# A change to a kernel

A Trainium2 kernel in Tile. Each change is traced through the code before it is run; then its result is given, and at the end why.

## The inputs

From the reference program:

~~~python
D_MODEL = 1024
BATCH = 1
SEQ = 512
DEPTH = 2
GRID_W = 64
CTX_LEN = 256
N_MIXERS = 4
MIX_CONV = 0
MIX_POOL = 1
MIX_MLA = 2
MIX_CHUNK = 3
BRANCH = D_MODEL
EPS = 1e-6
CONV_WIDTH = 31
POOL_WINDOWS = (2, 4, 8, 16)
POOL_GROUP = BRANCH // len(POOL_WINDOWS)
MLA_HEADS = D_MODEL // 128
MLA_NOPE = 128
MLA_ROPE = 64
MLA_V = 128
MLA_Q_RANK = 3 * D_MODEL // 8
MLA_KV_RANK = D_MODEL // 4
MLA_KVC = MLA_KV_RANK + MLA_ROPE
MLA_SCALE = (MLA_NOPE + MLA_ROPE) ** -0.5
ROPE_THETA = 10000.0
Q_BLOCK = 128
CHUNK = 128
CHUNK_GROUPS = 8
CHUNK_GC = BRANCH // CHUNK_GROUPS
DEPTH_2 = 1
SB_HEADS = 16
SB_HEAD_DIM = 64
SB_WIDTH = SB_HEADS * SB_HEAD_DIM
RET_HEADS = 4
RET_QK_DIM = 256
RET_V_DIM = 2 * RET_QK_DIM
RET_QK_WIDTH = RET_HEADS * RET_QK_DIM
RET_V_WIDTH = RET_HEADS * RET_V_DIM
N_BRANCH = 2
BLOCK = 128
D_FF = -(-8 * D_MODEL // (3 * 256)) * 256
ROPE_BASE = 10000.0
N_MOD = 6
IN_WIDTH = 3 * SB_WIDTH + 2 * RET_QK_WIDTH + 2 * RET_V_WIDTH + N_BRANCH * D_MODEL
def setup_inputs(seed=0):
    out = dict(first_inputs(seed))
    for name, value in second_inputs(seed + 1).items():
        if name != "x":
            out[name + "_2"] = value
    return out
def setup_inputs(seed=0):
    import zlib
    import numpy as np
    out = dict(_drawn_inputs(seed))
    spreads = {}
    factors = {'norm_g': 3.2,
     'b_mod': 5.792,
     'cv_db': 8.0,
     'cv_ln_g': 7.122,
     'cv_ln_b': 8.0,
     'pl_scale': 5.311,
     'g_norm1_2': 13.561,
     'b_branch_2': 62.926,
     'g_norm2_2': 13.07,
     'g_final_2': 8.145}
    for name, (base, spread) in spreads.items():
        noise = np.random.default_rng([zlib.crc32(name.encode()), seed]).standard_normal(out[name].shape)
        drawn = base * np.exp(spread * noise) if base else spread * noise
        out[name] = jnp.asarray(drawn.astype(out[name].dtype))
    for name, factor in factors.items():
        out[name] = (out[name] * factor).astype(out[name].dtype)
    return out
~~~

## The kernel

This version passes the check below.

~~~python
from contextlib import ExitStack
import numpy as np
import concourse.bass as bass
from concourse import mybir
from concourse._compat import with_exitstack
F32 = mybir.dt.float32
F32R = mybir.dt.float32r
AF = mybir.ActivationFunctionType
ALU = mybir.AluOpType
P = 128
T = 512
D = 1024
KC = D // P
DFF = 2816
NF = DFF // P
TAPS = 31
HALO = TAPS // 2
EPS = 1e-6
WINDOWS = (2, 4, 8, 16)
RET_HEADS = 4
BIG = -float(2.0 ** 100)
WIDE = T + 2 * 16
GB = 8
VEC = {}
_n = 0
for _name, _w in (
    ("norm_g0", 8), ("norm_g1", 8), ("b_mod0", 24), ("b_mod1", 24), ("dw", 8 * TAPS), ("db", 8), ("dwe", 256), ("dbe", 8),
    ("ln_g", 8), ("ln_b", 8), ("pl_scale", 8), ("b_ada", 48), ("g1", 8), ("g2", 8), ("gf", 8),
    ("b_br", 16),
):
    VEC[_name] = _n
    _n += _w
NVEC = _n
def of(name, pairs):
    return [(name, k, m) for k, m in pairs]
def blocks_m_major(ms, ks):
    return [(k, m) for m in ms for k in ks]
def blocks_k_major(ms, ks):
    return [(k, m) for k in ks for m in ms]
K8 = range(KC)
CV_FIRST = [0, 8, 1, 9, 2, 10]
CV_REST = [m for i in range(3, 8) for m in (i, 8 + i)] + list(range(16, 24))
TAIL = blocks_k_major(range(6), K8) + blocks_m_major((6, 7), K8)
GRP = [(k, 2 * g + m) for g in range(4) for m in range(2) for k in (2 * g, 2 * g + 1)]
SBQ, SBK, SBV, RQ, RK, RV, RG, BRS, BRR = 0, 8, 16, 24, 32, 40, 56, 72, 80
def wide(base, n=4):
    return [(k, base + i) for k in K8 for i in range(n)]
SB_ORDER = "q0 k0 q1 k1 v0 q2 k2 q3 k3 v1 q4 k4 q5 k5 v2 q6 k6 q7 k7 v3".split()
def in2(name, i):
    if name == "v":
        return wide(SBV + 2 * i, 2)
    if name in "qk":
        return blocks_m_major(((SBQ if name == "q" else SBK) + i,), K8)
    if name == "rqk":
        return blocks_m_major((RQ + 2 * i, RQ + 2 * i + 1, RK + 2 * i, RK + 2 * i + 1), K8)
    if name == "rv":
        return wide(RV + 4 * i)
    if name == "rg":
        return blocks_m_major(range(RG + 4 * i, RG + 4 * i + 4), K8)
    return blocks_m_major(range(BRS, BRS + 16), K8)
BLOCKS = of("cv_w_in", blocks_k_major(CV_FIRST, K8) + blocks_m_major(CV_REST, K8)) + of("cv_w_out", TAIL)
BLOCKS += of("pl_w_in", blocks_m_major(range(16), K8)) + of("pl_w_grp", GRP) + of("pl_w_out", TAIL)
for _w in SB_ORDER:
    BLOCKS += of("w_in_2", in2(_w[0], int(_w[1:])))
for _h in range(RET_HEADS):
    if _h == 0:
        BLOCKS += of("w_in_2", in2("rqk", 0) + in2("rg", 0) + in2("rv", 0))
        BLOCKS += of("w_proj_sb_2", blocks_m_major(K8, K8))
    else:
        BLOCKS += of("w_in_2", in2("rv", _h) + in2("rg", _h))
    BLOCKS += of("w_in_2", in2("rqk", _h + 1) if _h + 1 < RET_HEADS else in2("br", 0))
    BLOCKS += of("w_proj_ret_2", blocks_m_major(K8, range(4 * _h, 4 * _h + 4)))
BLOCKS += of("w_out_2", TAIL)
for _i in range(NF):
    BLOCKS += of("w_ffn_in_2", blocks_m_major((_i, NF + _i), K8))
BLOCKS += of("w_ffn_out_2", blocks_m_major(range(8), range(NF)))
LEAD = 2
@with_exitstack
def body(ctx: ExitStack, tc, ap, out):
    nc = tc.nc
    PS = bass.MemoryType.PSUM
    const = ctx.enter_context(tc.tile_pool(name="const", bufs=1))
    wst = ctx.enter_context(tc.tile_pool(name="wst", bufs=4))
    wsp = ctx.enter_context(tc.tile_pool(name="wsp", bufs=3))
    hp = ctx.enter_context(tc.tile_pool(name="hp", bufs=16))
    tiny = ctx.enter_context(tc.tile_pool(name="tiny", bufs=4))
    psm = ctx.enter_context(tc.tile_pool(name="psm", bufs=2, space=PS))
    psr = ctx.enter_context(tc.tile_pool(name="psr", bufs=2, space=PS))
    uid = [0]
    def nm(p):
        uid[0] += 1
        return f"{p}{uid[0]}"
    class Phase:
        def __init__(self, name, bufs):
            self.stack, self.name = ExitStack(), name
            self.pool = {}
            for t, n in bufs.items():
                kw = {"space": PS} if t in "zd" else {}
                self.pool[t] = self.stack.enter_context(tc.tile_pool(name=f"{name}_{t}", bufs=n, reuse_waits="tile", **kw))
        def close(self):
            self.stack.close()
    phase = [Phase("A", {"y": 5, "e": 9, "p": 3, "dg": 4, "v": 2, "c": 9, "a": 22, "g": 2, "z": 2, "d": 2})]
    def at(tag="a", dt=F32, n=T):
        return phase[0].pool[tag].tile([P, n], dt, tag=tag, name=nm(tag))
    def ht():
        return hp.tile([P, T], F32R, tag="h", name=nm("h"))
    def pm():
        return psm.tile([P, T], F32, tag="m", name=nm("m"))
    def pz():
        return at("z")
    def pr():
        return psr.tile([P, T], F32, tag="r", name=nm("r"))
    def f(x):
        return x.bitcast(F32)
    mm = nc.tensor.matmul
    V, A, G = nc.vector, nc.scalar, nc.gpsimd
    HALF = (slice(0, 64), slice(64, 128))
    vec = const.tile([P, NVEC], F32, name="vec")
    ident = const.tile([P, P], F32, name="ident")
    x = []
    with tc.high_priority(offset=10000):
        for k in range(KC):
            t = const.tile([P, T], F32, name=nm("x"))
            nc.sync.dma_start(out=t, in_=ap["xt"][k])
            x.append(t)
        nc.sync.dma_start(out=ident, in_=ap["cst"][:, 0:P])
        nc.sync.dma_start(out=vec, in_=ap["vec"])
    def vc(name, i, n=1):
        return vec[:, VEC[name] + i:VEC[name] + i + n]
    def silu_c(name):
        t = const.tile([P, D], F32, tag="cb", name=nm("cb"))
        nc.sync.dma_start(out=t, in_=ap[name].broadcast_to((P, D)))
        A.activation(out=t, in_=t, func=AF.Silu)
        return t
    with tc.high_priority(offset=10000):
        cb = [silu_c("c")]
    cst = at()
    nc.scalar.dma_start(out=cst, in_=ap["cst"])
    cstr = const.tile([P, 4 * P], F32R, name="cstr")
    V.tensor_copy(out=cstr, in_=cst)
    identr, tri, upper, mask = (cstr[:, i * P:(i + 1) * P] for i in range(4))
    ones1 = const.tile([P, 1], F32, name="ones1")
    V.memset(ones1, 1.0)
    avg = const.tile([P, P], F32, name="avg")
    V.memset(avg, 1.0 / P)
    halfn = const.tile([P, 4], F32, name="halfn")
    V.memset(halfn, -0.5)
    mod = const.tile([P, 96], F32, name="mod")
    b1 = const.tile([P, 32], F32, name="b1")
    V.tensor_scalar(out=b1[:, 0:8], in0=vc("b_mod0", 8, 8), scalar1=1.0, scalar2=None, op0=ALU.add)
    V.tensor_scalar(out=b1[:, 8:16], in0=vc("b_mod1", 8, 8), scalar1=1.0, scalar2=None, op0=ALU.add)
    V.tensor_scalar(out=b1[:, 16:24], in0=vc("b_ada", 8, 8), scalar1=1.0, scalar2=None, op0=ALU.add)
    V.tensor_scalar(out=b1[:, 24:32], in0=vc("b_ada", 32, 8), scalar1=1.0, scalar2=None, op0=ALU.add)
    def bias_of(j):
        if j < 24:
            return b1[:, j - 8:j - 7] if 8 <= j < 16 else vc("b_mod0", j)
        if j < 48:
            j -= 24
            return b1[:, j:j + 1] if 8 <= j < 16 else vc("b_mod1", j)
        j -= 48
        if 8 <= j < 16:
            return b1[:, j + 8:j + 9]
        if 32 <= j < 40:
            return b1[:, j - 8:j - 7]
        return vc("b_ada", j)
    done, pace = [0], [0]
    def gemv():
        i = done[0]
        if i >= 96:
            return
        done[0] += 1
        if i == 48:
            cb.append(silu_c("c_2"))
        j = MOD_ORDER[i]
        with tc.high_priority(offset=3000):
            t = at("g", F32, D) if "g" in phase[0].pool else wst.tile([P, D], F32, tag="w", name=nm("gw"))
            nc.sync.dma_start(out=t, in_=ap["wmod"][j])
        V.tensor_tensor_reduce(
            out=t, in0=t, in1=cb[-1], scale=1.0, scalar=bias_of(j),
            op0=ALU.mult, op1=ALU.add, accum_out=mod[:, j:j + 1])
    def need(n):
        while done[0] < n:
            gemv()
    at_block, loaded, groups = [0], [0], {}
    def group(g):
        while loaded[0] <= min(g + LEAD, len(BLOCKS) // GB - 1):
            n = loaded[0]
            loaded[0] += 1
            for _ in range(pace[0]):
                gemv()
            w = wst.tile([P, GB * P], F32, tag="w", name=nm("w"))
            with tc.high_priority(offset=3000):
                nc.sync.dma_start(out=w, in_=ap["weights"][n])
            hi = wsp.tile([P, GB * P], F32R, tag="hi", name=nm("whi"))
            lo = wsp.tile([P, GB * P], F32R, tag="lo", name=nm("wlo"))
            A.copy(out=hi, in_=w)
            V.tensor_sub(out=lo, in0=w, in1=f(hi))
            groups[n] = hi, lo
        return groups[g]
    def block(i, n=1):
        g, r = divmod(at_block[0] + i, GB)
        hi, lo = group(g)
        return hi[:, r * P:(r + n) * P], lo[:, r * P:(r + n) * P]
    def mm3(o, l, r, first, last):
        mm(o, l[0], r[0], start=first, stop=False)
        mm(o, l[0], r[1], start=False, stop=False)
        mm(o, l[1], r[0], start=False, stop=last)
    def cols(hl, a, b):
        return hl[0][:, a:b], hl[1][:, a:b]
    turn = [0]
    def acc():
        turn[0] += 1
        return pm() if turn[0] % 2 else pz()
    def lin(src, ms, kn, evac, halves=False, acc=acc):
        if not halves:
            for m in ms:
                o = acc()
                for k in range(kn):
                    mm3(o, block(0), src[k], k == 0, k == kn - 1)
                    at_block[0] += 1
                evac(m, o, 0, T)
            return
        for a in (0, T // 2):
            b = a + T // 2
            for i, m in enumerate(ms):
                o = acc()
                for k in range(kn):
                    mm3(o[:, a:b], block(i * kn + k), cols(src[k], a, b), k == 0, k == kn - 1)
                evac(m, o, a, b)
        at_block[0] += len(ms) * kn
    def lin_k(src, ms, kn, evac):
        os = [pm() if i < 2 else at("d") if i > 3 and "d" in phase[0].pool else pz() for i in range(len(ms))]
        for k in range(kn):
            s = src(k) if callable(src) else src[k]
            for i in range(len(ms)):
                mm3(os[i], block(0), s, k == 0, k == kn - 1)
                at_block[0] += 1
        for i, m in enumerate(ms):
            evac(m, os[i], 0, T)
    def split(src, scale=None, into=None, tag="a"):
        hi, lo = into or (at(tag, F32R), at(tag, F32R))
        if scale is None:
            A.copy(out=hi, in_=src)
            V.tensor_sub(out=lo, in0=src, in1=f(hi))
        else:
            A.mul(out=hi, in_=src, mul=scale)
            V.scalar_tensor_tensor(out=lo, in0=src, scalar=scale, in1=f(hi), op0=ALU.mult, op1=ALU.subtract)
        return hi, lo
    def split_in(t, a=0, b=T, into=None, eng=None, n=T, tag="a"):
        hi, lo = into or (at(tag, F32R, n), at(tag, F32R, n))
        V.tensor_copy(out=hi[:, a:b], in_=t[:, a:b])
        (eng or V).tensor_tensor(out=lo[:, a:b], in0=t[:, a:b], in1=f(hi[:, a:b]), op=ALU.subtract)
        return hi, lo
    class Stat:
        def __init__(self, eng):
            self.n, self.acc, self.eng = 0, None, eng
        def add(self, t):
            self.n += 1
            if self.n == 1:
                self.acc = t
                return
            n = self.acc
            self.eng.tensor_tensor(out=n, in0=self.acc, in1=t, op=ALU.add)
    def colsum(ps, c0, tiles, a, b):
        for j in range(a // P, b // P):
            for i, t in enumerate(tiles):
                mm(ps[:, c0 + j:c0 + j + 1], t[:, j * P:(j + 1) * P], ones1, start=i == 0, stop=i == len(tiles) - 1)
    def bcast(ps, r, a, b):
        for j in range(a // P, b // P):
            mm(ps[:, j * P:(j + 1) * P], r[:, j:j + 1].to_broadcast([P, P]), ident, start=True, stop=True)
    def rsqrt_mean(sq, n, a, b, rb, meanwhile=None):
        j0, j1 = a // P, b // P
        c = pr()
        colsum(c, 0, sq, a, b)
        v = tiny.tile([P, 4], F32, tag="v", name=nm("v"))
        V.tensor_scalar(out=v[:, j0:j1], in0=c[:, j0:j1], scalar1=1.0 / n, scalar2=EPS, op0=ALU.mult, op1=ALU.add)
        r = tiny.tile([P, 4], F32, tag="r", name=nm("r"))
        G.tensor_tensor(out=r[:, j0:j1], in0=v[:, j0:j1], in1=halfn[:, j0:j1], op=ALU.pow)
        if meanwhile:
            next(meanwhile)
        bcast(rb, r, a, b)
    class Norm:
        def __init__(self, gcol, shcol, tag, eng=G, n=5):
            self.g, self.sh, self.tag = gcol, shcol, tag
            self.sum, self.n = Stat(eng), n
            self.tail = {}
            self.h = {}
        def chunk(self, m, a, b):
            if m < self.n:
                t = at(self.tag)
                A.activation(out=t, in_=x[m], func=AF.Square)
                self.sum.add(t)
                return
            if m not in self.tail:
                self.tail[m] = at(self.tag)
            A.activation(out=self.tail[m][:, a:b], in_=x[m][:, a:b], func=AF.Square)
        def stat(self, a, b):
            self.rb = pr()
            rsqrt_mean([self.sum.acc, *self.tail.values()], D, a, b, self.rb)
        def finish(self, a, b):
            self.stat(a, b)
            for k in range(KC):
                self.make(k, a, b)
        def make(self, k, a, b, pool=False):
            if k not in self.h:
                self.h[k] = (ht(), ht())
            hi, lo = self.h[k]
            t = at(self.tag)[:, a:b]
            V.scalar_tensor_tensor(out=t, in0=x[k][:, a:b], scalar=self.g(k), in1=self.rb[:, a:b], op0=ALU.mult, op1=ALU.mult)
            A.activation(out=hi[:, a:b], in_=t, func=AF.Identity, bias=self.sh(k))
            if pool:
                A.activation(out=t, in_=t, func=AF.Identity, bias=self.sh(k))
                G.tensor_tensor(out=lo[:, a:b], in0=t, in1=f(hi[:, a:b]), op=ALU.subtract)
            else:
                V.scalar_tensor_tensor(out=lo[:, a:b], in0=t, scalar=self.sh(k), in1=f(hi[:, a:b]), op0=ALU.add, op1=ALU.subtract)
    geff = const.tile([P, 32], F32, name="geff")
    def make_geff(i, gname, sccol, k0=0, n=8):
        V.tensor_tensor(out=geff[:, 8 * i + k0:8 * i + k0 + n], in0=vc(gname, k0, n), in1=mod[:, sccol + k0:sccol + k0 + n], op=ALU.mult)
    n0 = Norm(lambda k: geff[:, k:k + 1], lambda k: mod[:, k:k + 1], "c")
    sq = []
    for k in range(KC):
        t = at("c")
        A.activation(out=t, in_=x[k], func=AF.Square)
        if k % 2:
            G.tensor_tensor(out=sq[-1], in0=sq[-1], in1=t, op=ALU.add)
        else:
            sq.append(t)
    n0.rb = pr()
    rsqrt_mean(sq, D, 0, T, n0.rb)
    dwr, dws = at("a", F32R, 256), at("a")
    A.copy(out=dwr, in_=vc("dwe", 0, 256))
    V.tensor_copy(out=dws[:, 0:256], in_=f(dwr))
    V.tensor_sub(out=dws[:, 256:512], in0=vc("dwe", 0, 256), in1=f(dwr))
    diag = const.tile([P, P // 2], F32, name="diag")
    V.tensor_tensor(out=diag, in0=ident[:, 0:P // 2], in1=ident[:, P // 2:P], op=ALU.add)
    def diagonals(i, g, n, eng):
        res = []
        for s in range(2):
            t = at("a" if i == ON_PE[0] else "dg", F32R)
            c = 256 * s + 64 * ON_PE.index(i) + 32 * g + 8 * n
            eng.tensor_tensor(
                out=t.rearrange("p (a b) -> p a b", a=8),
                in0=diag.unsqueeze(1).to_broadcast([P, 8, P // 2]),
                in1=dws[:, c:c + 8].unsqueeze(2).to_broadcast([P, 8, P // 2]), op=ALU.mult)
            res.append(t)
        return res
    early = []
    def h0(k):
        need(2 * k + 2)
        make_geff(0, "norm_g0", 8, k, 1)
        n0.make(k, 0, T, True)
        early.append(diagonals(ON_PE[0], k // 4, k % 4, G))
        return n0.h[k]
    WY = T + 2 * HALO
    H2 = T // 2
    WE = H2 + 16
    ytile, yc, cv = {}, {}, {}
    pending = {}
    sums = pr()
    summed = [0]
    shift = []
    def tap(i, j):
        c = VEC["dw"] + i * TAPS + j
        return vec[:, c:c + 1]
    def conv_vector(chunks):
        ys = [ytile.pop(i) for i in chunks]
        for i in chunks:
            cv[i] = at("d")
        for j in range(TAPS):
            for y, i in zip(ys, chunks):
                if j == 0:
                    V.tensor_scalar(out=cv[i], in0=y[:, 0:T], scalar1=tap(i, 0), scalar2=vc("db", i), op0=ALU.mult, op1=ALU.add)
                else:
                    V.scalar_tensor_tensor(out=cv[i], in0=y[:, j:j + T], scalar=tap(i, j), in1=cv[i], op0=ALU.mult, op1=ALU.add)
            yield
    def conv_pool(i):
        y, o = ytile.pop(i), at("v")
        A.activation(out=o, in_=y[:, 0:T], func=AF.Identity, scale=tap(i, 0), bias=vc("db", i))
        for j in range(1, TAPS):
            p = at("p")
            A.mul(out=p, in_=y[:, j:j + T], mul=tap(i, j))
            G.tensor_tensor(out=o, in0=o, in1=p, op=ALU.add)
            if j == TAPS - 1:
                cv[i] = o
            yield
    def conv_tensor(i):
        ys, o = ytile.pop(i), pz()
        for g in range(2):
            for n in range(4):
                dg = early.pop(0) if early else diagonals(i, g, n, G if i in DIAG_POOL else V)
                for j in range(4):
                    q = 15 - 4 * n - j
                    r = ys[g][0][:, q:q + H2], ys[g][1][:, q:q + H2]
                    mm3(o[:, g * H2:(g + 1) * H2], cols(dg, j * P, j * P + P), r, q == 15 and g == 0, q == 0 and g == 1)
                if g == 1 and n == 3:
                    cv[i] = o
                yield
    def conv_end(i, psum):
        v = cv.pop(i)
        if not shift:
            c = v
            if psum:
                c = at("c")
                A.copy(out=c, in_=v)
            m = pr()
            mm(m, avg, c, start=True, stop=True)
            s = at("a")
            A.copy(out=s, in_=m)
            shift.append(s)
        t = at("c")
        if i in ON_PE:
            for g in range(2):
                for p in range(2):
                    r = HALF[p]
                    V.scalar_tensor_tensor(
                        out=t[HALF[g], p:T:2], in0=v[r, g * H2:(g + 1) * H2], scalar=vc("dbe", 2 * ON_PE.index(i) + g)[r, :],
                        in1=shift[0][r, p:T:2], op0=ALU.add, op1=ALU.subtract)
        else:
            V.tensor_sub(out=t, in0=v, in1=shift[0])
        yc[i] = t
        q = at("c")
        A.activation(out=q, in_=t, func=AF.Square)
        for c, w in enumerate((t, q)):
            for j in range(4):
                mm(sums[:, 4 * c + j:4 * c + j + 1], w[:, j * P:(j + 1) * P], ones1, start=summed[0] == 0, stop=summed[0] >= 56, skip_group_check=True)
                summed[0] += 1
    def ev_in(m, o, a, b):
        if m < 8:
            pending[m] = o
            return
        if m < 16:
            i = m - 8
            s = at()
            A.activation(out=s, in_=o, func=AF.Sigmoid)
            v = pending.pop(i)
            if i in ON_PE:
                ytile[i] = []
                for g in range(2):
                    y = at("e", F32, WE)
                    V.memset(y[:, 0:8], 0.0)
                    V.memset(y[:, 7 + H2:WE], 0.0)
                    for p in range(2):
                        V.tensor_tensor(out=y[HALF[p], 7 + p:7 + p + H2], in0=v[HALF[g], p:T:2], in1=s[HALF[g], p:T:2], op=ALU.mult)
                    ytile[i].append(split_in(y, 0, WE, n=WE, tag="e"))
                return
            y = at("y", F32, WY)
            V.memset(y[:, 0:HALO], 0.0)
            V.memset(y[:, HALO + T:WY], 0.0)
            V.tensor_tensor(out=y[:, HALO:HALO + T], in0=v, in1=s, op=ALU.mult)
            ytile[i] = y
            return
        t = at()
        A.activation(out=t, in_=o, func=AF.Silu)
        pending[m] = t
    def chain(make, chunks):
        for i in chunks:
            yield from make(i)
    running = {"P": chain(conv_pool, ON_POOL), "E": chain(conv_tensor, ON_PE), "V": conv_vector(ON_DVE)}
    def advance(kind, n):
        for _ in range(n):
            next(running[kind], 0)
    with tc.manual_schedule(engines={mybir.EngineType.Activation, mybir.EngineType.Pool}):
        lin_k(h0, CV_FIRST, KC, ev_in)
        for act in PLAN:
            kind, i = act[0], int(act[1:])
            if kind == "l":
                lin(n0.h, (i,), KC, ev_in)
                advance("P", 4)
                advance("V", 2)
            elif kind == "s":
                for _ in range(i):
                    advance("E", 1)
                    advance("P", 1)
                advance("V", i // 2)
            elif kind in "PV":
                advance(kind, i)
            elif kind == "+":
                pace[0] = i
            else:
                conv_end(i, kind == "A")
    need(24)
    st = sums
    mean = tiny.tile([P, 4], F32, tag="v", name=nm("mean"))
    V.tensor_scalar(out=mean, in0=st[:, 0:4], scalar1=1.0 / D, scalar2=None, op0=ALU.mult)
    msq = tiny.tile([P, 4], F32, tag="v2", name=nm("msq"))
    V.tensor_tensor(out=msq, in0=mean, in1=mean, op=ALU.mult)
    var = tiny.tile([P, 4], F32, tag="v3", name=nm("var"))
    V.scalar_tensor_tensor(out=var, in0=st[:, 4:8], scalar=1.0 / D, in1=msq, op0=ALU.mult, op1=ALU.subtract)
    V.tensor_scalar(out=var, in0=var, scalar1=EPS, scalar2=None, op0=ALU.add)
    rl = tiny.tile([P, 4], F32, tag="r", name=nm("rl"))
    G.tensor_tensor(out=rl, in0=var, in1=halfn, op=ALU.pow)
    mr = tiny.tile([P, 4], F32, tag="r2", name=nm("mr"))
    V.scalar_tensor_tensor(out=mr, in0=mean, scalar=-1.0, in1=rl, op0=ALU.mult, op1=ALU.mult)
    rb, mb = pr(), pr()
    bcast(rb, rl, 0, T)
    bcast(mb, mr, 0, T)
    def z0(k):
        t = yc.pop(k)
        V.tensor_tensor(out=t, in0=t, in1=rb, op=ALU.mult)
        V.tensor_tensor(out=t, in0=t, in1=mb, op=ALU.add)
        A.activation(out=t, in_=t, func=AF.Silu, scale=vc("ln_g", k), bias=vc("ln_b", k))
        (V if k < 2 else G).tensor_tensor(out=t, in0=t, in1=pending.pop(16 + k), op=ALU.mult)
        return split_in(t)
    def residual(gate, norm):
        def ev(m, o, a, b):
            V.scalar_tensor_tensor(out=x[m][:, a:b], in0=o[:, a:b], scalar=gate(m), in1=x[m][:, a:b], op0=ALU.mult, op1=ALU.add)
            if norm is not None:
                norm.chunk(m, a, b)
                if m == 7:
                    norm.finish(a, b)
        return ev
    zs = [None] * KC
    def z0c(k):
        zs[k] = z0(k)
        return zs[k]
    pace[0] = 2
    n1 = Norm(lambda k: geff[:, 8 + k:9 + k], lambda k: mod[:, 24 + k:25 + k], "c")
    ev = residual(lambda m: mod[:, 16 + m:17 + m], n1)
    lin_k(z0c, range(6), KC, ev)
    need(40)
    make_geff(1, "norm_g1", 32)
    pace[0] = 1
    lin(zs, (6, 7), KC, ev, halves=True)
    cnt = []
    for i in range(4):
        t = at("v" if i < 2 else "p")
        nc.scalar.dma_start(out=t, in_=ap["cnt"][i])
        cnt.append(t)
    pooled, sg = {}, {}
    def pool_chunk(m, v):
        w = WINDOWS[m // 2]
        W = T + 16
        cur, n = v, 1
        while n < w:
            s = at("y", F32, W)
            G.tensor_tensor(out=s[:, 0:W - 2 * n + 1], in0=cur[:, 0:W - 2 * n + 1], in1=cur[:, n:W - n + 1], op=ALU.add)
            cur, n = s, 2 * n
        t = at("c")
        G.tensor_tensor(out=t, in0=cur[:, 8 - w // 2:8 - w // 2 + T], in1=cnt[m // 2], op=ALU.mult)
        V.tensor_sub(out=t, in0=t, in1=v[:, 8:8 + T])
        pooled[m] = split_in(t)
    vt = {}
    def ev_pl(m, o, a, b):
        if m < 8:
            if m not in vt:
                vt[m] = at("y", F32, T + 16)
                V.memset(vt[m][:, 0:8], 0.0)
                V.memset(vt[m][:, 8 + T:16 + T], 0.0)
            A.copy(out=vt[m][:, 8 + a:8 + b], in_=o[:, a:b])
            if b == T:
                pool_chunk(m, vt.pop(m))
        else:
            t = at()
            A.activation(out=t, in_=o, func=AF.Silu)
            sg[m - 8] = t
    lin(n1.h, (0, 1), KC, ev_pl, halves=True)
    lin(n1.h, range(2, 16), KC, ev_pl)
    need(64)
    make_geff(2, "g1", 56)
    z1 = [None] * KC
    def ev_g(m, o, a, b):
        t = at("c")
        V.scalar_tensor_tensor(out=t, in0=o, scalar=vc("pl_scale", m), in1=sg.pop(m), op0=ALU.mult, op1=ALU.mult)
        z1[m] = split_in(t)
    for g in range(4):
        lin([pooled[2 * g], pooled[2 * g + 1]], (2 * g, 2 * g + 1), 2, ev_g)
    n2 = Norm(lambda k: geff[:, 16 + k:17 + k], lambda k: mod[:, 48 + k:49 + k], "c")
    ev = residual(lambda m: mod[:, 40 + m:41 + m], n2)
    lin_k(z1, range(6), KC, ev)
    lin(z1, (6, 7), KC, ev, halves=True)
    phase[0].close()
    phase[0] = Phase("B", {"o": 8, "s": 22, "a": 24, "z": 4})
    h = n2.h
    BANKS = ([(0, 0, T)], [(1, 0, T - P), (3, T - P, P)], [(2, 0, 2 * P)])
    WHERE = {j: (n, off, w) for n, bank in enumerate(BANKS) for j, off, w in bank}
    q_, k_, v_, osb = {}, {}, {}, []
    def lin_in(m):
        o = pm()
        for k in range(KC):
            mm3(o, block(0), h[k], k == 0, k == KC - 1)
            at_block[0] += 1
            if k == KC // 2 - 1:
                yield
        return o
    def sb_lin(w):
        i = int(w[1:])
        if w[0] == "v":
            v_[i] = [at("a", F32R) for _ in range(4)]
            for j in range(4):
                o = pm()
                for k in range(KC):
                    wh, wl = block(2 * k, 2)
                    hh, hl = cols(h[k], j * P, j * P + P)
                    mm(o[:, 0:2 * P], hh, wh, start=k == 0, stop=False)
                    mm(o[:, 0:2 * P], hh, wl, start=False, stop=False)
                    mm(o[:, 0:2 * P], hl, wh, start=False, stop=k == KC - 1)
                t = v_[i][j].rearrange("p (h s d) -> p h s d", h=4, s=2)
                split(o[:, 0:2 * P].rearrange("p (h d) -> p h d", h=4), into=(t[:, :, 0, :], t[:, :, 1, :]))
                if j == 3:
                    at_block[0] += 2 * KC
                yield
            return
        o = yield from lin_in((SBQ if w[0] == "q" else SBK) + i)
        if w[0] == "q":
            q_[i] = sb_q(o)
        else:
            k_[i] = sb_k(o)
        yield
    def sb_q(o):
        res = []
        for a, b in (HALF, HALF[::-1]):
            t = at("a", F32R)
            A.mul(out=t[a], in_=o[a], mul=0.125)
            V.scalar_tensor_tensor(out=t[b], in0=o[a], scalar=0.125, in1=f(t[a]), op0=ALU.mult, op1=ALU.subtract)
            res.append(t)
        return res
    def sb_k(o):
        res, lo = [], at("a", F32R)
        for a, b in (HALF, HALF[::-1]):
            t = at("a", F32R)
            A.copy(out=t[a], in_=o[a])
            V.tensor_sub(out=lo[a], in0=o[a], in1=f(t[a]))
            V.tensor_copy(out=t[b], in_=f(t[a]))
            res.append(t)
        return res, lo
    def sb_scores(hd):
        i, r = hd // 2, HALF[hd % 2]
        q, kh, kl = q_[i][hd % 2], k_[i][0][hd % 2], k_[i][1]
        zs, sp = {}, {}
        for n in (1, 2, 0):
            bank = BANKS[n]
            z = pz() if n < 2 else pr()
            w = bank[-1][1] + bank[-1][2]
            for bi, (j, off, wj) in enumerate(bank):
                o = z[:, off:off + wj]
                mm(o, kh[:, j * P:j * P + P], q[:, j * P:T], start=bi == 0, stop=False, skip_group_check=True)
                mm(o, kl[r, j * P:j * P + P], q[r, j * P:T], start=False, stop=False, skip_group_check=True)
            if len(bank) == 2:
                m2 = z.rearrange("p (a b) -> p a b", a=4)[:, 0:4:3, :]
                mm(m2, identr, mask.unsqueeze(1).to_broadcast([P, 2, P]), start=False, stop=True, skip_group_check=True)
            else:
                mm(z[:, 0:P], identr, mask, start=False, stop=True, skip_group_check=True)
            zs[n] = z, w
        ts = {}
        for n, (z, w) in zs.items():
            t = at("s")
            V.tensor_scalar(out=t[:, 0:w], in0=z[:, 0:w], scalar1=40.0, scalar2=None, op0=ALU.min)
            A.activation(out=t[:, 0:w], in_=t[:, 0:w], func=AF.Exp)
            A.activation(out=t[:, 0:w], in_=t[:, 0:w], func=AF.Ln, bias=1.0)
            V.tensor_tensor(out=t[:, 0:w], in0=z[:, 0:w], in1=t[:, 0:w], op=ALU.max)
            ts[n] = t
            for j in {1: (), 2: (2, 1), 0: (0,)}[n]:
                (n1, o1, w1), (n2, o2, w2) = WHERE[j], WHERE[j + 1]
                t1 = ts[n1][:, o1 + P:o1 + w1]
                V.tensor_tensor(out=t1, in0=t1, in1=ts[n2][:, o2:o2 + w2], op=ALU.add)
            for n1 in {1: (), 2: (2, 1), 0: (0,)}[n]:
                sp[n1] = split_in(ts[n1], 0, zs[n1][1], eng=G, tag="s")
        return zs, sp
    def sb_weights(zs, sp):
        for part in range(2):
            for n, (z, w) in zs.items():
                mm(z[:, 0:w], tri, sp[n][part][:, 0:w], start=False, stop=True, skip_group_check=True)
            for j in (2, 1, 0):
                (n1, o1, w1), (n2, o2, w2) = WHERE[j], WHERE[j + 1]
                mm(zs[n1][0][:, o1 + P:o1 + w1], upper, sp[n2][part][:, o2:o2 + w2], start=False, stop=True, skip_group_check=True)
        aa = {}
        for n, (z, w) in zs.items():
            e = at("s")
            A.activation(out=e[:, 0:w], in_=z[:, 0:w], func=AF.Exp)
            aa[n] = split_in(e, 0, w, eng=G, tag="s")
        return aa
    def sb_out(hd, aa):
        i, r = hd // 2, HALF[hd % 2]
        o = pm()
        for j in range(4):
            n, off, w = WHERE[j]
            v = v_[i // 2][j][:, hd % 4 * P:hd % 4 * P + P]
            for p in range(2):
                mm(o[:, j * P:T], v, aa[n][p][:, off:off + w], start=j == 0 and p == 0, stop=j == 3 and p == 1)
        if hd % 2 == 0:
            osb.append(at("o"))
        t = osb[i][r, :]
        A.copy(out=t, in_=o[HALF[1 - hd % 2], :])
        V.tensor_tensor(out=t, in0=o[r, :], in1=t, op=ALU.add)
    rot = []
    def ret_qk(hd):
        if not rot:
            for i in range(2):
                rot.append(at("s"))
                nc.scalar.dma_start(out=rot[i], in_=ap["rot"][i])
        res = []
        for base in (RQ, RK):
            m = [at("s") for _ in range(4)]
            for c in range(2):
                o = yield from lin_in(base + 2 * hd + c)
                for i in range(2):
                    V.tensor_tensor(out=m[2 * i + c], in0=o, in1=rot[(i + c) % 2], op=ALU.mult)
                if c == 1:
                    G.tensor_tensor(out=m[0], in0=m[0], in1=m[1], op=ALU.subtract)
                    G.tensor_tensor(out=m[2], in0=m[2], in1=m[3], op=ALU.add)
                    res.append((split_in(m[0]), split_in(m[2])))
                yield
        ret_in[hd] = res
    ret_in = {}
    def fill_all():
        for w in SB_ORDER:
            yield from sb_lin(w)
        yield from ret_qk(0)
        for e in range(4):
            o = yield from lin_in(RG + e)
            gate0.append(at("s"))
            V.tensor_copy(out=gate0[-1], in_=o)
            yield
    gate0 = []
    fill = fill_all()
    def go(n):
        for _ in range(n):
            next(fill, 0)
    pace[0] = 0
    go(4)
    tc.keep_in_program_order(A.preload_act_table_set("natural_log_exp_and_others"))
    cur = [sb_scores(0), sb_scores(1)]
    go(8)
    last = None
    for hd in range(16):
        if last:
            sb_out(*last)
        last = hd, sb_weights(*cur.pop(0))
        go(1)
        if hd < 14:
            cur.append(sb_scores(hd + 2))
        go(2 if hd < 12 else 3 if hd < 15 else 1)
    sb_out(*last)
    go(99)
    pace[0] = 1
    def ret_gate(hd):
        sg = []
        def ev(m, o, a, b):
            t = at("s")
            A.activation(out=t, in_=o, func=AF.Silu)
            sg.append(t)
        lin(h, range(RG + 4 * hd, RG + 4 * hd + 4), KC, ev)
        return sg
    def lin_tok():
        os = [pm() if j < 2 else pz() for j in range(4)]
        for k in range(KC):
            wh, wl = block(0, 4)
            at_block[0] += 4
            for j, o in enumerate(os):
                hh, hl = cols(h[k], j * P, j * P + P)
                mm(o, hh, wh, start=k == 0, stop=False)
                mm(o, hh, wl, start=False, stop=False)
                mm(o, hl, wh, start=False, stop=k == KC - 1)
        return [split(o) for o in os]
    def ret_scores(hd, q, k_):
        dec = at("s")
        nc.scalar.dma_start(out=dec, in_=ap["dec"][hd])
        sc = {}
        for bank in BANKS:
            z = pz()
            n = bank[-1][1] + bank[-1][2]
            for bi, (j, off, w) in enumerate(bank):
                o = z[:, off:off + w]
                for c in range(2):
                    kl, ql = cols(k_[c], j * P, j * P + P), cols(q[c], j * P, T)
                    mm(o, kl[0], ql[0], start=bi == 0 and c == 0, stop=False, skip_group_check=True)
                    mm(o, kl[0], ql[1], start=False, stop=False, skip_group_check=True)
                    mm(o, kl[1], ql[0], start=False, stop=c == 1, skip_group_check=True)
            t = at("s")
            for j, off, w in bank:
                V.tensor_tensor(out=t[:, off:off + w], in0=z[:, off:off + w], in1=dec[:, 0:w], op=ALU.mult)
            s = split_in(t, 0, n, tag="s")
            for j, off, w in bank:
                sc[j] = cols(s, off, off + w)
        return sc
    def ret_out(sc, v, sg, meanwhile):
        sq = Stat(G)
        oo = []
        for e in range(4):
            o = pz()
            for j in range(4):
                vl = cols(v[j], e * P, e * P + P)
                mm(o[:, j * P:T], vl[0], sc[j][0], start=j == 0, stop=False)
                mm(o[:, j * P:T], vl[0], sc[j][1], start=False, stop=False)
                mm(o[:, j * P:T], vl[1], sc[j][0], start=False, stop=j == 3)
            oo.append(at("s"))
            V.tensor_copy(out=oo[e], in_=o)
            q2 = at("s")
            A.activation(out=q2, in_=o, func=AF.Square)
            sq.add(q2)
        rb = pr()
        next(meanwhile)
        rsqrt_mean([sq.acc], 512, 0, T, rb, meanwhile)
        for e in range(4):
            V.tensor_tensor(out=oo[e], in0=oo[e], in1=rb, op=ALU.mult)
            G.tensor_tensor(out=oo[e], in0=oo[e], in1=sg[e], op=ALU.mult)
        res = [split_in(t) for t in oo]
        for _ in meanwhile:
            pass
        return res
    def ev_sb(m, o, a, b):
        psb[m] = at()
        A.copy(out=psb[m], in_=o)
    def ev_ret(m, o, a, b):
        if m not in pret:
            pret[m] = at("o")
            A.copy(out=pret[m], in_=o)
        else:
            V.tensor_tensor(out=pret[m], in0=o, in1=pret[m], op=ALU.add)
    gret, merged = {}, [None] * KC
    def ev_br(m, o, a, b):
        t = at("s")
        A.activation(out=t, in_=o, func=AF.Sigmoid, bias=vc("b_br", m - BRS))
        if m < BRR:
            G.tensor_tensor(out=psb[m - BRS], in0=t, in1=psb[m - BRS], op=ALU.mult)
        else:
            gret[m - BRR] = t
    def ev_last(m, o, a, b):
        t = pret.pop(m)
        V.tensor_tensor(out=t, in0=o, in1=t, op=ALU.add)
        V.tensor_tensor(out=t, in0=t, in1=gret.pop(m), op=ALU.mult)
        V.tensor_tensor(out=t, in0=t, in1=psb.pop(m), op=ALU.add)
        merged[m] = split_in(t)
    def ret_branches():
        for m in range(BRS, BRS + 16):
            lin(h, (m,), KC, ev_br)
            yield
    def pairwise(steps):
        for i, _ in enumerate(steps):
            if i % 2:
                yield
    psb, pret = {}, {}
    for hd in range(RET_HEADS):
        q, k_ = ret_in.pop(hd)
        if hd == 0:
            osb = [split_in(osb[i], into=(at("o" if i else "s", F32R), at("s", F32R))) for i in range(KC)]
        v = lin_tok()
        sc = ret_scores(hd, q, k_)
        if hd == 0:
            lin(osb, range(8), KC, ev_sb)
            sg = gate0
            for t in sg:
                tc.keep_in_program_order(A.activation(out=t, in_=t, func=AF.Silu))
        else:
            sg = ret_gate(hd)
        res = ret_out(sc, v, sg, pairwise(ret_qk(hd + 1)) if hd < RET_HEADS - 1 else ret_branches())
        del sc, v, sg
        if hd < RET_HEADS - 1:
            lin(res, range(8), 4, ev_ret)
        else:
            lin(res, range(8), 4, ev_last)
    need(96)
    make_geff(3, "g2", 80)
    n3 = Norm(lambda k: geff[:, 24 + k:25 + k], lambda k: mod[:, 72 + k:73 + k], "s")
    ev = residual(lambda m: mod[:, 64 + m:65 + m], n3)
    lin_k(merged, range(6), KC, ev)
    lin(merged, (6, 7), KC, ev, halves=True)
    phase[0].close()
    phase[0] = Phase("C", {"c": 9, "a": 44, "z": 4})
    h = n3.h
    u2 = [None] * NF
    sil = {}
    def ev_f(m, o, a, b):
        if m < NF:
            if m not in sil:
                sil[m] = at("c")
            A.activation(out=sil[m][:, a:b], in_=o[:, a:b], func=AF.Silu)
            return
        i = m - NF
        t = sil[i]
        V.tensor_tensor(out=t[:, a:b], in0=o[:, a:b], in1=t[:, a:b], op=ALU.mult)
        u2[i] = split_in(t, a, b, u2[i])
    lin(h, (0, NF), KC, ev_f, halves=True)
    for i in range(1, NF):
        lin(h, (i, NF + i), KC, ev_f)
    fin = Norm(None, None, "c")
    def fin_finish(a, b):
        fin.stat(a, b)
        for k in range(KC):
            t = at("c")
            V.scalar_tensor_tensor(out=t[:, a:b], in0=x[k][:, a:b], scalar=vc("gf", k), in1=fin.rb[:, a:b], op0=ALU.mult, op1=ALU.mult)
            nc.sync.dma_start(out=out[k, :, a:b], in_=t[:, a:b])
    fin.finish = fin_finish
    ev = residual(lambda m: mod[:, 88 + m:89 + m], fin)
    lin(u2, range(7), NF, ev)
    lin(u2, (7,), NF, ev, halves=True)
    phase[0].close()
ON_DVE, ON_POOL, ON_PE, DIAG_POOL = (0, 2), (1, 3), (4, 5, 6, 7), (6,)
PLAN = (
    "P2 V1 l3 l11 l4 l12 l5 s2 l13 s2 l6 s2 l14 s2 C1 C4 l7 l15 l16 l17 l18 +1 s4 C3 A0 A2 l19 s4 C5 s4 l20 s4 C6 s4 s4 C7 "
    "l21 l22 l23"
).split()
MOD_ORDER = []
for _i in range(8):
    MOD_ORDER += [_i, 8 + _i]
MOD_ORDER += list(range(16, 96))
def columns(v):
    return np.ascontiguousarray(np.asarray(v, np.float32).reshape(-1, P).T)
def tables():
    i = np.arange(P)
    ident = np.eye(P)
    tri = -(i[:, None] >= i[None, :]).astype(np.float64)
    upper = -(i[:, None] < i[None, :]).astype(np.float64)
    mask = np.where(i[:, None] >= i[None, :], BIG, 0.0)
    cst = np.concatenate([ident, tri, upper, mask], 1).astype(np.float32)
    t = np.arange(T)
    cnt = np.stack([1.0 / (np.minimum(t + w // 2, T) - np.maximum(t - w // 2, 0)) for w in WINDOWS])
    cnt = np.ascontiguousarray(np.broadcast_to(cnt[:, None], (4, P, T))).astype(np.float32)
    gamma = 1.0 - 2.0 ** (-5.0 - np.arange(RET_HEADS))
    diff = t[None, :] - i[:, None]
    dec = np.stack([np.where(diff >= 0, g ** np.maximum(diff, 0), 0.0) / 16.0 for g in gamma]).astype(np.float32)
    inv = (np.float32(10000.0) ** (-np.arange(0, 256, 2, dtype=np.float32) / np.float32(256))).astype(np.float32)
    ang = (inv[:, None] * t[None, :].astype(np.float32)).astype(np.float64)
    rot = np.stack([np.cos(ang), np.sin(ang)]).astype(np.float32)
    return {"cst": cst, "cnt": cnt, "dec": dec, "rot": rot}
def taps_by_half(dw, db):
    w = np.zeros((2, P // 2, len(ON_PE), 2, 32), np.float32)
    for n, i in enumerate(ON_PE):
        t = np.ascontiguousarray(dw[:, i * P:(i + 1) * P].T).reshape(2, P // 2, TAPS).transpose(1, 0, 2)[:, :, ::-1]
        w[0, :, n, :, 1:32] = t
        w[1, :, n, :, 0:31] = t
    b = np.stack([db.reshape(8, 2, P // 2)[i] for i in ON_PE]).reshape(2 * len(ON_PE), P // 2).T
    return w.reshape(P, -1), np.concatenate([b, b], 0)
def arrays_of(i):
    i = {k: np.asarray(v) for k, v in i.items()}
    a = {}
    a["xt"] = np.ascontiguousarray(i["x"][0].T).reshape(KC, P, T)
    a["c"], a["c_2"] = i["c"].reshape(1, D), i["c_2"].reshape(1, D)
    wm = np.concatenate([i["w_mod"][0].T, i["w_mod"][1].T, i["w_ada_2"][0].T], 0).reshape(96, P, D)
    a["wmod"] = np.ascontiguousarray(wm)
    dw = i["cv_dw"][0]
    a["vec"] = np.concatenate([
        columns(i["norm_g"][0]), columns(i["norm_g"][1]), columns(i["b_mod"][0]), columns(i["b_mod"][1]),
        np.ascontiguousarray(dw.T.reshape(8, P, TAPS).transpose(1, 0, 2)).reshape(P, 8 * TAPS),
        columns(i["cv_db"][0]), *taps_by_half(dw, i["cv_db"][0]), columns(i["cv_ln_g"][0]), columns(i["cv_ln_b"][0]), columns(i["pl_scale"][0]),
        columns(i["b_ada_2"][0]), columns(i["g_norm1_2"][0]), columns(i["g_norm2_2"][0]), columns(i["g_final_2"]),
        columns(i["b_branch_2"][0]),
    ], 1)
    w = {n: i[n][0].reshape(i[n].shape[1] // P, P, -1, P) for n in dict.fromkeys(b[0] for b in BLOCKS) if n != "pl_w_grp"}
    g = i["pl_w_grp"][0].reshape(4, 2, P, 2, P)
    b = np.stack([g[m // 2, k % 2, :, m % 2, :] if n == "pl_w_grp" else w[n][k, :, m, :] for n, k, m in BLOCKS])
    a["weights"] = np.ascontiguousarray(b.reshape(-1, GB, P, P).transpose(0, 2, 1, 3)).reshape(-1, P, GB * P)
    a.update(tables())
    return a
def kernel(**inputs):
    import concourse.bacc as bacc
    import concourse.tile as tile
    from concourse.bass_utils import run_bass_kernel_spmd
    nc = bacc.Bacc("TRN2", target_bir_lowering=False, num_devices=1)
    arrays = arrays_of(inputs)
    ap = {n: nc.dram_tensor(f"in_{n}", a.shape, mybir.dt.from_np(a.dtype), kind="ExternalInput").ap() for n, a in arrays.items()}
    out = nc.dram_tensor("out_x", (KC, P, T), F32, kind="ExternalOutput").ap()
    with tile.TileContext(nc) as tc:
        body(tc, ap, out)
    r = run_bass_kernel_spmd(nc, [{f"in_{n}": a for n, a in arrays.items()}], core_ids=[0])
    got = np.asarray(r.results[0]["out_x"])
    return np.ascontiguousarray(got.reshape(D, T).T).reshape(1, T, D)
~~~

## The check

Each version is built for the chip and then run in the instruction-level simulator with its race detector on. The run must end, and the outputs must be finite and agree with the reference within bounds. A version can fail by a data race, a semaphore race, a deadlock, NaN or inf, wrong values, a read of memory that it has not written, or a refusal by the build. The simulator fills memory that was never written with NaN and refuses most reads of bytes that still belong to an earlier tile. Tile gives a tile its slot at its first write; tiles of one tag take their slots in the order in which the code first writes them, while other ready work may be reordered; a deadlock over slots is found when the kernel is built.

## Change 1, to the kernel above

~~~diff
--- before.py
+++ after.py
@@ -99,7 +99,7 @@
                 self.pool[t] = self.stack.enter_context(tc.tile_pool(name=f"{name}_{t}", bufs=n, reuse_waits="tile", **kw))
         def close(self):
             self.stack.close()
-    phase = [Phase("A", {"y": 5, "e": 9, "p": 3, "dg": 4, "v": 2, "c": 9, "a": 22, "g": 2, "z": 2, "d": 2})]
+    phase = [Phase("A", {"y": 4, "e": 14, "p": 3, "dg": 4, "v": 2, "c": 9, "a": 20, "g": 2, "z": 2, "d": 2})]
     def at(tag="a", dt=F32, n=T):
         return phase[0].pool[tag].tile([P, n], dt, tag=tag, name=nm(tag))
     def ht():
@@ -118,7 +118,7 @@
     vec = const.tile([P, NVEC], F32, name="vec")
     ident = const.tile([P, P], F32, name="ident")
     x = []
-    with tc.high_priority(offset=10000):
+    with tc.high_priority(offset=20000):
         for k in range(KC):
             t = const.tile([P, T], F32, name=nm("x"))
             nc.sync.dma_start(out=t, in_=ap["xt"][k])
@@ -181,9 +181,9 @@
     def need(n):
         while done[0] < n:
             gemv()
-    at_block, loaded, groups = [0], [0], {}
+    at_block, loaded, groups, lead = [0], [0], {}, [LEAD]
     def group(g):
-        while loaded[0] <= min(g + LEAD, len(BLOCKS) // GB - 1):
+        while loaded[0] <= min(g + lead[0], len(BLOCKS) // GB - 1):
             n = loaded[0]
             loaded[0] += 1
             for _ in range(pace[0]):
@@ -262,9 +262,10 @@
             n = self.acc
             self.eng.tensor_tensor(out=n, in0=self.acc, in1=t, op=ALU.add)
     def colsum(ps, c0, tiles, a, b):
-        for j in range(a // P, b // P):
-            for i, t in enumerate(tiles):
-                mm(ps[:, c0 + j:c0 + j + 1], t[:, j * P:(j + 1) * P], ones1, start=i == 0, stop=i == len(tiles) - 1)
+        for i, t in enumerate(tiles):
+            for j in range(a // P, b // P):
+                first = i == 0 and j == a // P
+                mm(ps[:, c0 + j:c0 + j + 1], t[:, j * P:(j + 1) * P], ones1, start=first, stop=i == len(tiles) - 1, skip_group_check=True)
     def bcast(ps, r, a, b):
         for j in range(a // P, b // P):
             mm(ps[:, j * P:(j + 1) * P], r[:, j:j + 1].to_broadcast([P, P]), ident, start=True, stop=True)
@@ -316,17 +317,6 @@
     geff = const.tile([P, 32], F32, name="geff")
     def make_geff(i, gname, sccol, k0=0, n=8):
         V.tensor_tensor(out=geff[:, 8 * i + k0:8 * i + k0 + n], in0=vc(gname, k0, n), in1=mod[:, sccol + k0:sccol + k0 + n], op=ALU.mult)
-    n0 = Norm(lambda k: geff[:, k:k + 1], lambda k: mod[:, k:k + 1], "c")
-    sq = []
-    for k in range(KC):
-        t = at("c")
-        A.activation(out=t, in_=x[k], func=AF.Square)
-        if k % 2:
-            G.tensor_tensor(out=sq[-1], in0=sq[-1], in1=t, op=ALU.add)
-        else:
-            sq.append(t)
-    n0.rb = pr()
-    rsqrt_mean(sq, D, 0, T, n0.rb)
     dwr, dws = at("a", F32R, 256), at("a")
     A.copy(out=dwr, in_=vc("dwe", 0, 256))
     V.tensor_copy(out=dws[:, 0:256], in_=f(dwr))
@@ -346,9 +336,10 @@
         return res
     early = []
     def h0(k):
-        need(2 * k + 2)
         make_geff(0, "norm_g0", 8, k, 1)
         n0.make(k, 0, T, True)
+        block(0)
+        need(min(2 * k + 4, 16))
         early.append(diagonals(ON_PE[0], k // 4, k % 4, G))
         return n0.h[k]
     WY = T + 2 * HALO
@@ -459,8 +450,22 @@
     def advance(kind, n):
         for _ in range(n):
             next(running[kind], 0)
-    with tc.manual_schedule(engines={mybir.EngineType.Activation, mybir.EngineType.Pool}):
+    lead[0] = 1
+    with tc.manual_schedule(engines=HAND):
+        n0 = Norm(lambda k: geff[:, k:k + 1], lambda k: mod[:, k:k + 1], "c")
+        sq = []
+        for k in range(KC):
+            t = at("c")
+            A.activation(out=t, in_=x[k], func=AF.Square)
+            if k in (1, 3, 5):
+                G.tensor_tensor(out=sq[-1], in0=sq[-1], in1=t, op=ALU.add)
+            else:
+                sq.append(t)
+        n0.rb = pr()
+        need(2)
+        rsqrt_mean(sq, D, 0, T, n0.rb)
         lin_k(h0, CV_FIRST, KC, ev_in)
+        lead[0] = LEAD
         for act in PLAN:
             kind, i = act[0], int(act[1:])
             if kind == "l":
@@ -550,7 +555,7 @@
             if b == T:
                 pool_chunk(m, vt.pop(m))
         else:
-            t = at()
+            t = at("dg" if m < 12 else "a")
             A.activation(out=t, in_=o, func=AF.Silu)
             sg[m - 8] = t
     lin(n1.h, (0, 1), KC, ev_pl, halves=True)
@@ -885,6 +890,7 @@
     lin(u2, range(7), NF, ev)
     lin(u2, (7,), NF, ev, halves=True)
     phase[0].close()
+HAND = {getattr(mybir.EngineType, e) for e in ("Activation", "Pool", "DVE", "PE")}
 ON_DVE, ON_POOL, ON_PE, DIAG_POOL = (0, 2), (1, 3), (4, 5, 6, 7), (6,)
 PLAN = (
     "P2 V1 l3 l11 l4 l12 l5 s2 l13 s2 l6 s2 l14 s2 C1 C4 l7 l15 l16 l17 l18 +1 s4 C3 A0 A2 l19 s4 C5 s4 l20 s4 C6 s4 s4 C7 "
~~~

### Trace

1. The diff, in order.
 - Phase A slots: `y` 5→4, `e` 9→14, `a` 22→20.
 - Priority of the x, ident and vec loads: 10000→20000.
 - `group` reads `lead[0]` instead of `LEAD` (slots of `w`, `hi`, `lo`).
 - `colsum` puts tiles outside and columns inside, with one `start` per PSUM tile.
 - The `n0` statistics (tags `c`, `r`, `v`) move from before the diagonals into the manual block.
 - `h0` drops its leading `need(2*k+2)` and gains `block(0)` and `need(min(2*k+4, 16))`.
 - The manual block now covers Activation, Pool, DVE and PE. The square sum keeps tiles 6 and 7 apart, `need(2)` is added, and `lead` is 1, then `LEAD`.
 - `ev_pl` puts `sg[0..3]` in `dg`.
 - `HAND` is a new global.

2. Names. `HAND` is set at module level, before `kernel` can call `body`. `lead` is a list set beside `group`. `n0` is a local of `body`, assigned before `lin_k(h0, ...)` calls the closure. No name is read unbound.

3. Space. A `y` slot is 542*4 = 2168 bytes, padded to 2176, an `e` slot 272*4 = 1088, an `a` slot 2048. The change is -2176 + 5*1088 - 2*2048 = -832 bytes per partition. Phase A shrinks slightly.

4. `colsum`. Does a column without `start` add to stale data? For a=0, b=512, the matmul at i=0, j=0 has start=True. The Trainium skill's PSUM page says such a write clears the written bits over the whole 2 KiB bank for the written quadrants. All 128 partitions are written. The i=0 matmuls for j=1,2,3 then find clear bits and overwrite; i=1 onwards adds. For the half a=256, the start falls on j=2 of a fresh `c = pr()`, and only columns 2 and 3 are read. With a single tile (`[sq.acc]`) the i=0 pass alone is right.

5. Outside the manual block, could PE issue j=1 before the starting j=0? Both read `tiles[0]` and `ones1`. In Norm, `tiles[0]` is `self.sum.acc`, whose last add covers the full width, so the inputs of the two become ready together; j=0 is first in the code, and Tile keeps two TensorE instructions on one bank of a PSUM tile in queue order. A tail tile ready earlier gives (i=1, j), which overlaps (i=0, j) in its column and depends on it. `sums` in `conv_end` uses this same pattern of one start per bank. Matmuls complete in program order, so issue order is enough here.

6. Values in `h0`. `MOD_ORDER` begins 0,8,1,9. `need(2)` writes mod[0] and mod[8] before `h0(0)` reads them through `make_geff` and `sh(0)`. `h0(0)` ends with need(4), giving mod[1] and mod[9] for k=1. `h0(3)` does need(10), giving mod[4] and mod[12] for k=4. `h0(6)` does need(16), giving mod[7] and mod[15] for k=7. Every column precedes its reader. The `g` tag has 2 slots, and gemv n reuses that of n-2, whose DVE read is earlier.

7. Square sum. Tiles 0+1, 2+3, 4+5, 6, 7 make five entries, all passed to `rsqrt_mean`. Eight `c` tiles fit in nine. `make` needs more, and the squares' last readers are matmuls or adds already written.

8. Weight ring under strict order. With lead 1, `block(0)` at k=0 loads groups 0 and 1. At k=4, at_block is 24, so g=3 and group 4 is loaded, taking the `hi` slot of group 1; blocks 8..15 were multiplied at k=1 and 2. With lead 2, at_block 48 gives g=6 and loads 7 and 8; group 8 takes group 5's slot, read by blocks 40..47. No load waits for a later matmul.

9. Slots for a tag's peak in code order are enough, also now that DVE and PE cannot reorder. `y`: chunks 0, 1, 2 come from `lin_k` and chunk 3 from l11, four in all, exactly the pool. Later `vt` has at most two alive, and in `pool_chunk` the live set is v, cur and the new s, or in the half pass, where cur is v, it is v, s and one more `vt`: three at most.

10. `e`. Each PE chunk keeps four tiles and has one transient y. By l13: 4 + 4 + 1 = 9. By l14 six E steps have run, so chunk 4's first pair is free: 2 + 4 + 4 + 1 = 11. By l15 chunk 4 is finished (eight steps) and 5, 6, 7 are held: 4 + 4 + 4 + 1 = 13. Nine slots would block here under strict DVE order; fourteen do not.

11. `a` in the block. `dws` 1, early diagonals 16, one sigmoid tile: 18 of 20. The 16 are consumed by the eight E steps before C4. Later come `dws`, `shift`, eight Silu tiles: 10, plus a sigmoid. In z0, `zs` grows to 16 while `pending` drains, so 16 at k=7.

12. `a` in the pool mixer is the tight place. `pooled` holds 16 and sg[4..7] hold 4: 20 of 20. `z1[0]` wants two more, while pooled[0] and [1] are still to be read by the m=1 matmuls. Is that a deadlock? This code is outside the manual block. The m=1 matmuls write another accumulator and need nothing from `z1[0]`; ev_g's first instruction writes `c`, not `a`, and frees the PSUM tile. After m=0 and 1, four slots free up, exactly for z1[0] and z1[1]. Groups 1 and 2 repeat it, and sg[4], sg[5] add room. The old count was 16 + 8 = 24 against 22 slots and relied on the same reordering more heavily.

13. `dg` for sg[0..3]: four slots, same [P, T] size, and the diagonals' last matmuls are in conv 7. They are held until ev_g(0..3), and nothing else takes `dg` in that span.

14. PSUM in strict order. `lin_k` uses two `m`, two `z`, two `d`. cv[0] and cv[2] first write `d` at V1, after `ev_in(10)` has read it. conv_tensor(4) takes one `z`; l13 takes the other, l12's being read by then. l6 gets `m` after l12's evacuation frees l4. l14 takes `z` after l13 was read. conv 5 and l19 share `z`, and conv 6 starts after C5. `psr`: c and n0.rb, then m and sums, whose first writes follow n0.rb's last reader. rb and mb come after `var` has read sums.

15. `c` in `conv_end`: eight `yc` plus one q is 9 of 9; the extra copy is made only when `shift` is empty and psum is true, and C1 passes false. `hp` has 16 slots for 16 `n0.h` tiles, last read by l23 before `n1` writes.

16. Neighbours. The moved statistics carry no manual waits; data dependencies cover them. The internals of `manual_schedule` for DVE and PE are not printed.

17. Weighing. No value is read before it is written, and no tag exceeds its peak in strict order. The riskiest places are the full `a` pool at `z1[0]`, closed by the m=1 matmuls being independent of it, and the new `start=first`, closed by the bank-wide clearing. What remains is a slot cycle hidden in the builder's handling of four hand-ordered engines. The forecast is that it passes.

Verdict before the run: it passes the check (chance of passing: 84 in 100).

### Result

The version passed the check.

## Why change 1 passed

A near version deadlocked:

~~~text
DeadlockException: Deadlock detected!
Tile a621_3317 (needed by I-3318, InstActivation from kernel.py::559) is waiting for a slot of tag 'a' of pool 'A_a' (bufs=20); all of that tag's slots are held by a512_2791, a513_2792, a517_2826, a518_2827, a528_2875, a529_2876, a539_2924, a540_2925, a551_2975, a552_2976, a563_3026, a564_3027, a577_3082, a578_3083, a590_3135, a591_3136, a597_3173, a603_3209, a609_3245, a615_3281.
Tile m646_3446 (needed by I-3456, InstMatmult from kernel.py::205) is waiting for a slot of tag 'm' of pool 'psm' (bufs=2); all of that tag's slots are held by m616_3283, m628_3355.
[cut]
~~~

From that version to this one:

~~~diff
--- before.py
+++ after.py
@@ -556,5 +556,5 @@
                 pool_chunk(m, vt.pop(m))
         else:
-            t = at()
+            t = at("dg" if m < 12 else "a")
             A.activation(out=t, in_=o, func=AF.Silu)
             sg[m - 8] = t
~~~

The tightest place is the pool mixer's `a` tag. `pooled` keeps eight split pairs, 16 tiles, and eight `sg` tiles follow. With `t = at("dg" if m < 12 else "a")`, four go to `dg` and four to `a`: 20 of 20. Every Silu of `ev_pl` then gets a slot, so its PSUM accumulator is freed. The group matmuls can run, and `z1[0]` takes slots once both matmul sets over `pooled[0]` and `pooled[1]` have finished.

The near version asked for 16 + 8 = 24. Its message lists 16 pooled tiles plus `a597`, `a603`, `a609`, `a615`, with `a621`, the Silu output for m=12, waiting. Evacuation stops there. `m616` and `m628`, by their numbering the accumulators of m=12 and m=14, fill both `m` slots. `m646`, likely the first group output, cannot start, yet only the group matmuls would release `pooled`.

The kernel before the change also needed 24, with 22 slots. Only m=14 and m=15 waited there, which left one `m` and one `z` slot for group 0. Its matmuls freed four `a` slots. Rule: tiles of one tag take slots in code order, as the section on the check states; the list of holders in the message agrees with it.

On a chip. No chip run of this version is shown, and a pass in the simulator leaves that open.

The trace in hindsight. The forecast was right. Step 12 decided it, with step 13: 16 `pooled` plus four `sg` fill 20 slots, and the group 0 matmuls need no new `a` tile. Step 12 leaves out the PSUM half, that a blocked Silu keeps its accumulator; two spare accumulators are what carried the earlier 24 against 22.
Step 11 is false where it says "10, plus a sigmoid": the last sigmoid belongs to `l15`, before the Silus of `l16` to `l23`. The 10 is too high as well: `PLAN` has all 32 E steps and `C7` before `l21`, so `dws` and `shift` have had their last readers when the last three Silus are written. Code order gives 7 at `l20` and 8 at `l23`.
Steps 9, 10 and 14 take strict DVE and PE order from `manual_schedule`, whose body is not printed. The pass settles step 17's doubt about a slot cycle at build, and in the simulator the one-start `colsum`. That nine `e` slots would block is not run.

To carry over. When a change shrinks a pool, count the tiles alive across the stage that frees them, and also how many PSUM accumulators stay held by evacuations waiting for a slot. The consumer's matmuls still need theirs, here one `m` and one `z`.
